# A change to a kernel

A Trainium2 kernel in Tile. Each change is traced through the code before it is run; then its result is given, and at the end why.

## The inputs

From the reference program:

~~~python
D_MODEL = 1024
BATCH = 1
SEQ = 256
DEPTH = 2
HEAD_DIM = 64
NSA_HEADS = 6
NSA_KV_GROUPS = 2
NSA_REP = NSA_HEADS // NSA_KV_GROUPS
N_BRANCH = 3
CMP_LEN = 32
CMP_STRIDE = 16
CMP_HIDDEN = 2 * HEAD_DIM
SEL_BLOCK = 64
SEL_TOP_N = 16
WINDOW = 512
NSA_Q_BLOCK = 32
MLA_HEADS = 5
MLA_Q_RANK = 256
MLA_KV_RANK = 128
MLA_NOPE_DIM = 64
MLA_ROPE_DIM = 32
MLA_V_DIM = 64
ATTN_Q_BLOCK = 128
RET_HEADS = 5
RET_CHUNK = 128
ROPE_THETA = 500000.0
PARTIAL_ROPE_DIM = HEAD_DIM // 4
RET_THETA = 10000.0
D_FF = 4 * D_MODEL
NORM_EPS = 1e-6
NEG_INF = -1e30
FORCE_SCORE = 1e9
NSA_Q_W = NSA_HEADS * HEAD_DIM
NSA_KV_W = NSA_KV_GROUPS * HEAD_DIM
NSA_GATE_W = NSA_HEADS * N_BRANCH
MLA_OUT_W = MLA_HEADS * MLA_V_DIM
RET_W = RET_HEADS * HEAD_DIM
MIX_WIDTH = NSA_Q_W + MLA_OUT_W + RET_W
IN_SIZES = (NSA_Q_W, NSA_KV_W, NSA_KV_W, NSA_KV_W, NSA_KV_W, NSA_KV_W, NSA_KV_W, NSA_GATE_W,
            MLA_Q_RANK, MLA_KV_RANK, MLA_ROPE_DIM, RET_W, RET_W, RET_W, RET_W)
CONV_K = 3
def setup_inputs(seed=0):
    out = dict(first_inputs(seed))
    for name, value in second_inputs(seed + 1).items():
        if name != "x":
            out[name + "_2"] = value
    return out
def setup_inputs(seed=0):
    import zlib
    import numpy as np
    out = dict(_drawn_inputs(seed))
    spreads = {}
    factors = {'cmp_pos_k': 8.0,
     'mla_q_norm': 8.0,
     'mla_kv_norm': 8.0,
     'ret_gn_gain': 6.011,
     'pool_scale_2': 3.314,
     'q_norm_w_2': 8.0,
     'k_norm_w_2': 8.0}
    for name, (base, spread) in spreads.items():
        noise = np.random.default_rng([zlib.crc32(name.encode()), seed]).standard_normal(out[name].shape)
        drawn = base * np.exp(spread * noise) if base else spread * noise
        out[name] = __import__('jax').numpy.asarray(drawn.astype(out[name].dtype))
    for name, factor in factors.items():
        out[name] = (out[name] * factor).astype(out[name].dtype)
    return out
~~~

## The kernel

This version passes the check below. Parts that the changes do not touch are left out, as marked.

~~~python
import math
from contextlib import ExitStack
import numpy as np
import concourse.bass as bass
import concourse.tile as tile
from concourse import mybir
F32 = mybir.dt.float32
F32R = mybir.dt.float32r
BF16 = mybir.dt.bfloat16
I32 = mybir.dt.int32
AF = mybir.ActivationFunctionType
OP = mybir.AluOpType
AX = mybir.AxisListType
D = 1024
S = 256
L = 2
KD = D // 128
FF1 = 4096
FF2 = 2816
EPS = 1e-6
HD = 64
ROPE = {"p": (0, 8), "m": (8, 16), "r": (24, 32), "q": (56, 8)}
NF = 64
def _in_cols():
    off = np.cumsum([0, 384, 128, 128, 128, 128, 128, 128, 18, 256, 128, 32, 320, 320, 320, 320])
    (nsa_q, k_cmp, v_cmp, k_slc, v_slc, k_win, v_win, gate, cq, ckv, kpe, rq, rk, rv, rg) = [
        np.arange(a, b) for a, b in zip(off[:-1], off[1:])]
    q = nsa_q.reshape(2, 3, 64).transpose(1, 0, 2).ravel()
    g = gate.reshape(2, 3, 3).transpose(2, 1, 0).ravel()
    chunks = {
        "nq": q,
        "nk": np.concatenate([k_slc, k_win, k_cmp]),
        "nv": np.concatenate([v_slc, v_win, v_cmp]),
        "mla": np.concatenate([cq, ckv, kpe, g]),
        "rq": rq, "rk": rk, "rv": rv, "rg": rg,
    }
    return chunks
IN1 = _in_cols()
def _in2_cols():
    c = {}
    c["pool"] = np.arange(0, 256)
    u, b, cc = np.arange(256, 512), np.arange(512, 768), np.arange(768, 1024)
    c["cv0"] = np.concatenate([u[:128], cc[:128]])
    c["cv1"] = np.concatenate([u[128:], cc[128:]])
    c["cb"] = b
    for i, n in enumerate("qkv"):
        c["a" + n] = np.arange(1024 + 512 * i, 1024 + 512 * (i + 1))
    g = 2560 + np.arange(3072).reshape(3, 8, 128)
    for m in range(0, 8, 2):
        for b in range(3):
            c[f"g{m}{b}"] = np.concatenate([g[b, m], g[b, m + 1]])
    return c
IN2 = _in2_cols()
def _blk(W, cols=None):
    if cols is not None:
        W = W[:, cols]
    K, N = W.shape
    return W.reshape(K // 128, 128, N)
def _slabs(name, K, n, kstep, nstep):
    out = []
    for c0 in range(0, n, nstep):
        for k0 in range(0, K // 128, kstep):
            out.append((name, k0, min(kstep, K // 128 - k0), c0, min(nstep, n - c0)))
    return out
def plan1():
    p = []
    for n in IN1:
        w = len(IN1[n])
        p += _slabs(n, D, w, 8 if w <= 256 else 4, w)
    p += _slabs("w_out", D, D, 2, D)
    p += _slabs("w_up", D, FF1, 8, 256)
    p += _slabs("w_down", FF1, D, 2, D)
    return p
def plan2():
    p = []
    for n in IN2:
        w = len(IN2[n])
        p += _slabs(n, D, w, 8 if w <= 256 else 4, w)
    p += _slabs("p", D, D, 8, 256)
    p += _slabs("w_out", D, D, 2, D)
    p += _slabs("gu", D, 2 * FF2, 8, 256)
    p += _slabs("w_down", FF2, D, 2, D)
    p += _slabs("ada", D, 6 * D, 4, 512)
    return p
def offsets(plan):
    o, at = {}, 0
    for s in plan:
        o[s] = at
        at += s[2] * 128 * s[4]
    return o, at
def pack(plan, mats):
    o, total = offsets(plan)
    out = np.empty(total, np.float32)
    for s in plan:
        name, k0, kk, c0, n = s
        a = mats[name][k0:k0 + kk, :, c0:c0 + n].transpose(1, 0, 2)
        out[o[s]:o[s] + a.size] = a.ravel()
    return out
def consts():
    c = {}
    c["ident"] = np.eye(128, dtype=np.float32)
    i = np.arange(128)
    c["mask"] = np.where(i[None, :] <= i[:, None], 0.0, -1e30).astype(np.float32)
# ... lines 104 to 116 left out
    bm = np.zeros((128, 2))
# ... lines 118 to 126 left out
    inv.append(np.power(np.float32(500000.0), -e, dtype=np.float32))
    c["inv"] = np.broadcast_to(np.concatenate(inv)[None], (128, 64))
    rc = np.zeros((128, 2, 256))
    for tt in range(2):
# ... lines 131 to 137 left out
def _cat(parts):
    o, at = {}, 0
    for k, v in parts.items():
        o[k] = (at, v.shape[1])
        at += v.shape[1]
    return np.ascontiguousarray(np.concatenate(list(parts.values()), axis=1)), o
def _fm(v):
    return np.ascontiguousarray(v.reshape(-1, 128).T)
def _rows(v):
    return np.broadcast_to(v.reshape(1, -1), (128, v.size))
SMALL1 = {"ln1": 8, "ln2": 8, "pos": 32, "w2": 128, "qn": 2, "kvn": 1}
SMALL2 = {"n1": 8, "n2": 8, "b": 48, "pw": 128, "ps": 2, "cw": 6, "qn": 64, "kn": 64}
def _soff(spec):
    o, at = {}, 0
    for k, n in spec.items():
        o[k] = (at, n)
        at += n
    return o, at
def host(inputs):
    I = {k: np.asarray(v) for k, v in inputs.items()}
    A = {}
# ... lines 159 to 163 left out
    A["c"] = _fm(I["c_2"].reshape(-1))
    out_rows = np.concatenate([np.arange(384).reshape(2, 3, 64).transpose(1, 0, 2).ravel(), np.arange(384, 1024)])
    for l in range(L):
        m = {}
# ... lines 168 to 172 left out
        A[f"w1_{l}"] = pack(plan1(), m)
        A[f"cw1_{l}"] = np.concatenate([I["cmp_w1_" + s][l].reshape(16, 128, 128).transpose(1, 0, 2).reshape(128, -1)
                                        for s in "kv"], axis=1)
        uq = _blk(I["mla_w_uq"][l]).transpose(1, 0, 2).reshape(128, -1)
        ukv = I["mla_w_ukv"][l].reshape(128, 5, 2, 64).transpose(0, 2, 1, 3).reshape(128, -1)
        A[f"mw_{l}"] = np.concatenate([uq, ukv], axis=1)
        sm = {
            "ln1": _fm(I["ln1_gain"][l]), "ln2": _fm(I["ln2_gain"][l]),
            "pos": np.concatenate([I["cmp_pos_" + s][l].reshape(16, 128).T for s in "kv"], axis=1),
            "w2": np.concatenate([I["cmp_w2_" + s][l] for s in "kv"], axis=1),
            "qn": _fm(I["mla_q_norm"][l]), "kvn": _fm(I["mla_kv_norm"][l]),
        }
        A[f"s1_{l}"], _ = _cat(sm)
        A[f"gn_{l}"] = I["ret_gn_gain"][l].reshape(1, 320)
        m = {}
        for n in IN2:
            m[n] = _blk(I["w_in_2"][l], IN2[n])
        m["p"] = _blk(np.concatenate([I["p_pool_2"][l], I["p_conv_2"][l], I["p_attn_2"][l]], axis=0))
        m["w_out"] = _blk(I["w_out_2"][l])
        gu = np.concatenate([I["w_gate_2"][l].reshape(D, -1, 1, 128), I["w_up_2"][l].reshape(D, -1, 1, 128)], axis=2)
        m["gu"] = _blk(gu.reshape(D, -1))
        m["w_down"] = _blk(I["w_down_2"][l])
# ... lines 195 to 197 left out
        cw = I["conv_w_2"][l].reshape(3, 2, 128).transpose(2, 1, 0).reshape(128, -1)
        sm = {
            "n1": _fm(I["norm1_w_2"][l]), "n2": _fm(I["norm2_w_2"][l]), "b": _fm(I["b_ada_2"][l]),
            "pw": pw, "ps": _fm(I["pool_scale_2"][l]), "cw": cw,
            "qn": _rows(I["q_norm_w_2"][l]), "kn": _rows(I["k_norm_w_2"][l]),
        }
        A[f"s2_{l}"], _ = _cat(sm)
        A[f"b2_{l}"] = I["b_ada_2"][l].reshape(1, 6 * D)
    return {k: np.ascontiguousarray(v) for k, v in A.items()}
class Net:
    def __init__(self, tc, ctx, A, out, dump=None):
        self.tc, self.nc, self.A, self.out = tc, tc.nc, A, out
        self.dump = dump or {}
        pool = lambda n, b, **k: ctx.enter_context(tc.tile_pool(name=n, bufs=b, **k))
        self.cp = pool("cp", 1)
        self.raw = pool("raw", 4)
        self.wp = pool("wp", 3)
        self.ap = pool("ap", 2)
        self.wk = pool("wk", 2)
        self.sm = pool("sm", 2)
        self.ps = pool("ps", 1, space=bass.MemoryType.PSUM)
        self.plans = {1: offsets(plan1())[0], 2: offsets(plan2())[0]}
    def c(self, shape, name):
        return self.wk.tile(shape, F32, name=name, tag="c", bufs=7)
    def big_const(self, k):
        a, n = self.o_cst[k]
        t = self.cp.tile([128, n], F32, name=k, tag="bigc")
        self.nc.sync.dma_start(t, self.A["cst"][:, a:a + n])
        return t
    def bank(self, tag):
        return self.ps.tile([128, 512], F32, name="ps_" + tag, tag=tag, bufs={"g": 4, "s": 3, "p": 1}[tag])
    def fetch(self, name, off, row, n):
        a = self.A[name]
        t = self.raw.tile([128, 2048], F32, name="raw")
        self.nc.sync.dma_start(t[:, :n], bass.AP(tensor=a.tensor, offset=a.offset + off, ap=[[row, 128], [1, n]]))
        return t
    def slab(self, b, l, key, split=True):
        name, k0, kk, c0, n = key
        raw = self.fetch(f"w{b}_{l}", self.plans[b][key], kk * n, kk * n)
        if not split:
            return raw[:, :kk * n].rearrange("p (k n) -> p k n", k=kk)
        hi = self.wp.tile([128, 2048], F32R, name="hi")
        lo = self.wp.tile([128, 2048], F32R, name="lo")
        self.split_sb(raw[:, :kk * n], hi[:, :kk * n], lo[:, :kk * n])
        v = lambda t: t[:, :kk * n].rearrange("p (k n) -> p k n", k=kk)
        return v(hi), v(lo)
    def split_sb(self, src, hi, lo):
        self.nc.scalar.activation(hi, src, AF.Copy)
        self.nc.vector.tensor_tensor(lo, src, hi.bitcast(F32), op=OP.subtract)
    def split_ps(self, ps, hi, lo, scale=None):
        if scale is None:
            self.nc.scalar.activation(hi, ps, AF.Copy)
            self.nc.vector.tensor_tensor(lo, ps, hi.bitcast(F32), op=OP.subtract)
        else:
            self.nc.scalar.activation(hi, ps, AF.Copy, scale=scale)
            self.nc.vector.scalar_tensor_tensor(lo, ps, scale, hi.bitcast(F32), op0=OP.mult, op1=OP.subtract)
    def mm3(self, out, l, r, start, stop):
        mm = self.nc.tensor.matmul
        mm(out, l[0], r[0], start=start, stop=False, skip_group_check=True)
        mm(out, l[0], r[1], start=False, stop=False, skip_group_check=True)
        mm(out, l[1], r[0], start=False, stop=stop, skip_group_check=True)
    def mm(self, out, l, r, start=True, stop=True):
        self.nc.tensor.matmul(out, l, r, start=start, stop=stop, skip_group_check=True)
    def pair(self, name, bufs=None):
        return [self.ap.tile([128, KD, S], F32R, name=name + s, tag="act" + s, bufs=bufs) for s in "hl"]
    def rsqrt(self, ms, n, scale, name):
        nc = self.nc
        v = self.sm.tile([128, 16], F32, name="rs_v")[:, :n]
        i = self.sm.tile([128, 16], I32, name="rs_i")[:, :n]
        y = self.sm.tile([128, 16], F32, name=name, bufs=4)[:, :n]
        a = self.sm.tile([128, 16], F32, name="rs_a")[:, :n]
        nc.vector.tensor_scalar(v, ms, scale, EPS, op0=OP.mult, op1=OP.add)
        nc.vector.tensor_scalar(i, v.bitcast(I32), 1, None, op0=OP.logical_shift_right)
        nc.vector.tensor_scalar(y.bitcast(I32), i, -1.0, 1597463007.0, op0=OP.mult, op1=OP.add)
        nc.vector.tensor_scalar(v, v, -0.5, None, op0=OP.mult)
        for _ in range(3):
            if n == 1:
                nc.vector.scalar_tensor_tensor(a, y, v, y, op0=OP.mult, op1=OP.mult)
            else:
                nc.vector.tensor_tensor(a, y, y, op=OP.mult)
                nc.vector.tensor_tensor(a, a, v, op=OP.mult)
            nc.vector.scalar_tensor_tensor(y, a, 1.5, y, op0=OP.add, op1=OP.mult)
        return y
    def rope(self, x, kind, t, nh, eng=None):
        e = eng or self.nc.vector
        off, nf = ROPE[kind]
        T = self.T
# ... lines 285 to 288 left out
        bv = b.rearrange("p (h two f) -> p h two f", h=nh, two=2)
        cc = T[:, t, None, 0:2, off:off + nf].to_broadcast([128, nh, 2, nf])
        ns = T[:, t, None, 2, off:off + nf].to_broadcast([128, nh, nf])
        s = T[:, t, None, 3, off:off + nf].to_broadcast([128, nh, nf])
        e.tensor_tensor(av, xv, cc, op=OP.mult)
        e.tensor_tensor(bv[:, :, 0], xv[:, :, 1], ns, op=OP.mult)
        e.tensor_tensor(bv[:, :, 1], xv[:, :, 0], s, op=OP.mult)
        e.tensor_tensor(xv, av, bv, op=OP.add)
    def setup(self):
        nc, A, cp = self.nc, self.A, self.cp
        self.x = cp.tile([128, 2, D], F32, name="x")
# ... lines 300 to 305 left out
        keep = cp.tile([128, split], F32, name="cst")
        at = o["decay"][0]
# ... lines 308 to 312 left out
        def C(k):
            a, n = o[k]
            return keep[:, a:a + n] if a < split else once[:, a - split:a - split + n]
        self.ident = C("ident")
        self.cneg = C("cneg").rearrange("p (t n) -> p t n", t=2)
        self.cok = C("cok").rearrange("p (t n) -> p t n", t=2)
        self.bm = C("bm")
        inv = C("inv")
        self.identb = cp.tile([128, 128], BF16, name="identb")
        self.maskb = cp.tile([128, 128], BF16, name="maskb")
        nc.vector.tensor_copy(self.identb, self.ident)
        nc.vector.tensor_copy(self.maskb, C("mask"))
        self.ones = cp.tile([128, 128], F32, name="ones")
        nc.vector.memset(self.ones, 1.0)
        posi = cp.tile([128, 2, 2], I32, name="posi")
# ... lines 328 to 330 left out
        pos = cp.tile([128, 2, 2], F32, name="posf")
        nc.vector.tensor_copy(pos, posi)
        wk = self.wk
        ang = wk.tile([128, 2, NF], F32, name="su0", tag="c", bufs=7)
        r = wk.tile([128, 2, NF], F32, name="su1", tag="c", bufs=7)
        k = wk.tile([128, 2, NF], F32, name="su2", tag="c", bufs=7)
# ... lines 337 to 349 left out
        pi = 3.1415925
        nc.vector.tensor_scalar(r, r, -pi, pi, op0=OP.max, op1=OP.min)
        self.T = cp.tile([128, 2, 4, NF], F32, name="T")
# ... lines 353 to 361 left out
        for l in range(L):
            for lst, nm, oo, nn in ((self.s1, "s1", o1, n1), (self.s2, "s2", o2, n2)):
                t = cp.tile([128, nn], F32, name=f"{nm}_{l}")
                nc.sync.dma_start(t, A[f"{nm}_{l}"])
                lst.append({k: t[:, a:a + n] for k, (a, n) in oo.items()})
        cv = cp.tile([128, 8], F32, name="cv")
        ct = cp.tile([128, 8], F32, name="ct")
        self.csil = cp.tile([128, 8], F32, name="csil")
        nc.sync.dma_start(cv, A["c"])
        nc.scalar.activation(ct, cv, AF.Tanh, scale=0.5)
        nc.vector.scalar_tensor_tensor(ct, ct, 1.0, cv, op0=OP.add, op1=OP.mult)
        nc.vector.tensor_scalar(self.csil, ct, 0.5, None, op0=OP.mult)
        self.kcb = cp.tile([128, 2, 16], F32, name="kcb")
        nc.vector.memset(self.kcb, 0.0)
        self.hid = cp.tile([128, 4, 2, 16], F32, name="hid")
        nc.vector.memset(self.hid, 0.0)
    def sumsq(self, t):
        ss = self.sm.tile([128, 2], F32, name="ss")
        junk = self.c([128, 512], "junk")
        for c in range(2):
            self.nc.scalar.activation(junk, self.x[:, t, c * 512:(c + 1) * 512], AF.Square, accum_out=ss[:, c:c + 1])
        s = self.sm.tile([128, 1], F32, name="ss1")
        self.nc.vector.tensor_tensor(s, ss[:, 0:1], ss[:, 1:2], op=OP.add)
        return s
    def rstd(self, t, name):
        return self.rsqrt(self.sumsq(t), 1, 1.0 / D, name)
    def raw_T(self, h, gain, t):
        nc = self.nc
        for c in range(2):
            p = self.bank("s").rearrange("p (k n) -> p k n", k=4)
            for k in range(4):
                nc.tensor.transpose(p[:, k], self.x[:, t, (c * 4 + k) * 128:(c * 4 + k + 1) * 128], self.ident)
            for k in range(4):
                kk = c * 4 + k
                sl = slice(t * 128, (t + 1) * 128)
                self.split_ps(p[:, k], h[0][:, kk, sl], h[1][:, kk, sl], scale=gain[:, kk:kk + 1])
    def mod_T(self, h, a, sh, rs, t):
        nc = self.nc
        xs = self.wk.tile([128, D], F32, name="xs", tag="qkT", bufs=1)
# ... lines 401 to 413 left out
    def gemm_tok(self, b, l, name, h, post):
        keys = [k for k in self.plans[b] if k[0] == name]
        n = keys[0][4]
        W = [(k, self.slab(b, l, k)) for k in keys]
        for t in range(2):
            p = self.bank("g")
            sl = slice(t * 128, (t + 1) * 128)
            for key, w in W:
                for k in range(key[2]):
                    kk = key[1] + k
                    self.mm3(p[:, :n], (h[0][:, kk, sl], h[1][:, kk, sl]), (w[0][:, k], w[1][:, k]),
                             kk == 0, kk == KD - 1)
            post(t, p)
    def gemm_feat(self, w, h, cols, out, start=True, stop=True):
        for k in range(KD):
            self.mm3(out, (w[0][:, k, cols], w[1][:, k, cols]), (h[0][:, k], h[1][:, k]), start and k == 0,
                     stop and k == KD - 1)
    def acc_tok(self):
        return [[self.bank("g") for _ in range(2)] for _ in range(2)]
    def down(self, acc, parts, first, last):
        for t in range(2):
            sl = slice(t * 128, (t + 1) * 128)
            for c in range(2):
                for i, (h, w) in enumerate(parts):
                    for k in range(2):
                        self.mm3(acc[t][c], (h[0][:, k, sl], h[1][:, k, sl]),
                                 (w[0][:, k, c * 512:(c + 1) * 512], w[1][:, k, c * 512:(c + 1) * 512]),
                                 first and i == 0 and k == 0, last and i == len(parts) - 1 and k == 1)
    def attn(self, units, O, gate=None, first=True, last=True, scale=None):
        nc = self.nc
        nu = len(units)
        nm = self.sm.tile([128, 2, 3], F32, name="nm")
        su = self.sm.tile([128, 2, 2], F32, name="su")
        P = self.wk.tile([128, 2, 384], F32, name="P", bufs=2)
        sc = []
        for u, (q, k, v, row) in enumerate(units):
            p = self.bank("s")
            self.mm(p[:, 0:128], q[:, 0:128], k[:, 0:128], True, False)
            self.mm(p[:, 0:128], self.identb, self.maskb, False, True)
            self.mm(p[:, 128:384], q[:, 128:256], k, True, False)
            self.mm(p[:, 256:384], self.identb, self.maskb, False, True)
            nc.vector.tensor_reduce(nm[:, u], p[:, 0:384].rearrange("p (b n) -> p b n", b=3), axis=AX.X, op=OP.max,
                                    negate=True)
            sc.append(p)
        nc.vector.tensor_tensor(nm[:, :nu, 1], nm[:, :nu, 1], nm[:, :nu, 2], op=OP.min)
        for u, p in enumerate(sc):
            nc.scalar.activation(P[:, u, 0:128], p[:, 0:128], AF.Exp, bias=nm[:, u, 0:1], accum_out=su[:, 0, u:u + 1])
            nc.scalar.activation(P[:, u, 128:384], p[:, 128:384], AF.Exp, bias=nm[:, u, 1:2],
                                 accum_out=su[:, 1, u:u + 1])
        r = self.sm.tile([128, 2, 2], F32, name="rr")
        nc.vector.tensor_scalar(r[:, :, :nu], su[:, :, :nu], 1e-30, None, op0=OP.max)
        nc.vector.reciprocal(r[:, :, :nu], r[:, :, :nu])
        if gate is not None:
            nc.vector.tensor_tensor(r[:, :, :nu], r[:, :, :nu], gate, op=OP.mult)
        for u, (q, k, v, row) in enumerate(units):
            nc.vector.tensor_scalar(P[:, u, 0:128], P[:, u, 0:128], r[:, 0, u:u + 1], None, op0=OP.mult)
            nc.vector.tensor_scalar(P[:, u, 128:384], P[:, u, 128:384], r[:, 1, u:u + 1], None, op0=OP.mult)
            pt = self.bank("p")
            for j in range(3):
                nc.tensor.transpose(pt[:, j * 128:(j + 1) * 128], P[:, u, j * 128:(j + 1) * 128], self.ident)
            PT = self.wk.tile([128, 384], F32, name="PT", bufs=2)
            nc.scalar.activation(PT, pt[:, :384], AF.Copy)
            self.mm(O[row:row + 64, 0:256], v[0], PT[:, 0:256], first, False)
            self.mm(O[row:row + 64, 128:256], v[1], PT[:, 256:384], False, last)
    def mod_begin(self, l):
        cp = self.cp
        m = {
            "fm": cp.tile([128, 32], F32, name=f"modfm{l}"),
            "g1": cp.tile([128, D], F32, name="g1b", tag="g1b"),
            "g2": cp.tile([128, D], F32, name="g2b", tag="g2b"),
        }
        return m
    def mod_chunk(self, l, m, ch):
# ... lines 487 to 489 left out
        for half in range(2):
            w = self.slab(2, l, ("ada", half * 4, 4, ch * 512, 512), split=False)
            for k in range(4):
                kk = half * 4 + k
                cs = self.csil[:, kk:kk + 1]
                if kk == 0:
                    nc.vector.tensor_scalar(acc, w[:, k], cs, None, op0=OP.mult)
                else:
                    nc.vector.scalar_tensor_tensor(acc, w[:, k], cs, acc, op0=OP.mult, op1=OP.add)
        p = self.bank("p")
        if piece in (2, 5):
            dst = m["g1" if piece == 2 else "g2"][:, c0:c0 + 512]
            a = self.A[f"b2_{l}"]
            nc.sync.dma_start(dst, bass.AP(tensor=a.tensor, offset=a.offset + ch * 512, ap=[[0, 128], [1, 512]]))
            self.mm(p, self.ones, acc)
            nc.vector.tensor_tensor(dst, p, dst, op=OP.add)
        else:
            for j in range(4):
                self.mm(p[:, j:j + 1], acc[:, j * 128:(j + 1) * 128], self.ones[:, 0:1])
            i = {0: 0, 1: 1, 3: 2, 4: 3}[piece] * 8 + c0 // 128
            nc.vector.tensor_tensor(m["fm"][:, i:i + 4], p[:, 0:4], self.s2[l]["b"][:, ch * 4:ch * 4 + 4], op=OP.add)
    def mod_end(self, l, m):
        nc = self.nc
        s = self.s2[l]
        a = self.cp.tile([128, 2, 8], F32, name=f"moda{l}")
        fm = m["fm"].rearrange("p (i k) -> p i k", i=4)
        for i, n in ((0, "n1"), (1, "n2")):
            nc.vector.scalar_tensor_tensor(a[:, i], fm[:, 2 * i + 1], 1.0, s[n], op0=OP.add, op1=OP.mult)
        m["a1"], m["a2"], m["sh1"], m["sh2"] = a[:, 0], a[:, 1], fm[:, 0], fm[:, 2]
    def layer1(self, l, fill):
        nc, wk, s = self.nc, self.wk, self.s1[l]
        x = self.x
        h = self.pair("h")
        rs = []
        for t in range(2):
            self.raw_T(h, s["ln1"], t)
            rs.append(self.rstd(t, "rst"))
        mix = self.pair("mix")
        ts = lambda t: slice(t * 128, (t + 1) * 128)
        qkT = wk.tile([128, 5, S], F32, name="qkT", bufs=1)
        qT, kT = qkT[:, 0:3], qkT[:, 3:5]
        nv = wk.tile([128, 2, 256], F32, name="nv", bufs=1)
        X = [self.c([128, 2, 128], f"X{kv}") for kv in range(2)]
        G = wk.tile([128, 2, 18], F32, name="G", bufs=1)
        def post_nq(t, p):
            a = self.c([128, 384], "nq")
            nc.scalar.activation(a, p[:, :384], AF.Copy, scale=rs[t])
            self.rope(a.rearrange("p (h d) -> p h d", d=HD)[:, :, 0:16], "p", t, 6)
            pt = self.bank("p").rearrange("p (k n) -> p k n", k=4)
            for j in range(3):
                nc.tensor.transpose(pt[:, j], a[:, j * 128:(j + 1) * 128], self.ident)
            nc.scalar.activation(qT[:, :, ts(t)], pt[:, 0:3], AF.Copy, scale=0.125)
        def pairs_T(a, kv, t):
            pt = self.bank("p").rearrange("p (k n) -> p k n", k=4)
            two = self.c([128, 2, 2, 64], "two")
            av = a.rearrange("p (g d) -> p g d", g=2)
            for z in range(2):
                nc.gpsimd.tensor_copy(two[:, :, z], av)
            for g in range(2):
                nc.tensor.transpose(pt[:, g], two[:, g].rearrange("p z d -> p (z d)"), self.ident)
            for lp in range(2):
                pr = slice(lp * 64, lp * 64 + 64)
                src = pt[pr, 0:2].rearrange("p g (m two) -> p g m two", two=2)[:, :, :, lp]
                (nc.vector.tensor_copy if lp else nc.scalar.copy)(X[kv][pr, :, t * 64:(t + 1) * 64], src)
        def post_nk(t, p):
            a = self.c([128, 384], "nk")
            nc.scalar.activation(a, p[:, :384], AF.Copy, scale=rs[t])
            self.rope(a.rearrange("p (h d) -> p h d", d=HD)[:, :, 0:16], "p", t, 6)
            pt = self.bank("p").rearrange("p (k n) -> p k n", k=4)
            for j in range(2):
                nc.tensor.transpose(pt[:, j], a[:, j * 128:(j + 1) * 128], self.ident)
            nc.vector.tensor_copy(kT[:, :, ts(t)], pt[:, 0:2])
            pairs_T(a[:, 256:384], 0, t)
        def post_nv(t, p):
            nc.scalar.activation(nv[:, t], p[:, :256], AF.Copy, scale=rs[t])
            a = self.c([128, 128], "vcmp")
            nc.scalar.activation(a, p[:, 256:384], AF.Copy, scale=rs[t])
            pairs_T(a, 1, t)
        self.gemm_tok(1, l, "nq", h, post_nq)
        self.gemm_tok(1, l, "nk", h, post_nk)
        self.gemm_tok(1, l, "nv", h, post_nv)
        mqT = wk.tile([96, 5, S], F32, name="mqT", bufs=1)
        mkT = wk.tile([96, 5, S], F32, name="mkT", bufs=1)
        mv = wk.tile([128, 2, 320], F32, name="mv", bufs=1)
        mw = self.fetch(f"mw_{l}", 0, 1600, 1600)
        uq = mw[:, :960].rearrange("p (k n) -> p k n", k=2)
        ukv = mw[:, 960:1600]
        def post_mla(t, p):
            a = self.c([128, 434], "mla")
            nc.scalar.activation(a, p[:, :434], AF.Copy, scale=rs[t])
            nc.scalar.activation(G[:, t], a[:, 416:434], AF.Tanh, scale=0.5)
            nc.vector.tensor_scalar(G[:, t], G[:, t], 0.5, 0.5, op0=OP.mult, op1=OP.add)
            ms = self.sm.tile([128, 2], F32, name="mss")
            junk = self.c([128, 512], "junk")
            nc.scalar.activation(junk[:, :256], a[:, 0:256], AF.Square, accum_out=ms[:, 0:1])
            nc.scalar.activation(junk[:, 256:384], a[:, 256:384], AF.Square, accum_out=ms[:, 1:2])
            nc.vector.tensor_scalar(ms[:, 0:1], ms[:, 0:1], 0.5, None, op0=OP.mult)
            r = self.rsqrt(ms, 2, 1.0 / 128, "mrs")
            rq = self.sm.tile([128, 1], F32, name="mrq")
            nc.vector.tensor_scalar(rq, r[:, 0:1], 96.0 ** -0.5, None, op0=OP.mult)
            self.rope(a[:, None, 384:416], "m", t, 1)
            pt = self.bank("p").rearrange("p (k n) -> p k n", k=4)
            cT = self.c([128, 3, 128], "cT")
            for j in range(3):
                nc.tensor.transpose(pt[:, j], a[:, j * 128:(j + 1) * 128], self.ident)
                gain = s["qn"][:, j:j + 1] if j < 2 else s["kvn"]
                nc.scalar.activation(cT[:, j], pt[:, j], AF.Copy, scale=gain)
            q = self.c([128, 5, 96], "mq")
            pq = self.bank("s")
            for j in range(2):
                self.mm(pq[:, :480], cT[:, j], uq[:, j], j == 0, j == 1)
            nc.scalar.activation(q, pq[:, :480].rearrange("p (h d) -> p h d", h=5), AF.Copy, scale=rq)
            self.rope(q[:, :, 64:96], "m", t, 5)
            k = self.c([128, 5, 96], "mk")
            pk = self.bank("s")
            self.mm(pk[:, :320], cT[:, 2], ukv[:, 0:320])
            nc.scalar.activation(k[:, :, 0:64], pk[:, :320].rearrange("p (h d) -> p h d", h=5), AF.Copy,
                                 scale=r[:, 1:2])
            nc.gpsimd.tensor_copy(k[:, :, 64:96], a[:, None, 384:416].to_broadcast([128, 5, 32]))
            pv = self.bank("s")
            self.mm(pv[:, :320], cT[:, 2], ukv[:, 320:640])
            nc.vector.tensor_scalar(mv[:, t], pv[:, :320], r[:, 1:2], None, op0=OP.mult)
            for src, dst in ((q, mqT), (k, mkT)):
                for h0 in (0, 3):
                    n = min(3, 5 - h0)
                    pt = self.bank("p").rearrange("p (k n) -> p k n", k=4)
                    for j in range(n):
                        nc.tensor.transpose(pt[:96, j], src[:, h0 + j], self.ident)
                    nc.vector.tensor_copy(dst[:, h0:h0 + n, ts(t)], pt[:96, 0:n])
        self.gemm_tok(1, l, "mla", h, post_mla)
        hp = self.bank("s")
        for kv in range(2):
            cw = self.fetch(f"cw1_{l}", kv * 2048, 4096, 2048).rearrange("p (j n) -> p j n", j=16)
            XX = self.c([128, 2, 2, 128], "XX")
            for z in range(2):
                at = (kv * 2 + z) * 8
                pos = s["pos"][:, None, at:at + 8].to_broadcast([128, 32, 8])
                nc.vector.tensor_tensor(XX[:, z].rearrange("p g (n j) -> p (g n) j", j=8),
                                        X[kv].rearrange("p g (n j) -> p (g n) j", j=8), pos, op=OP.add)
            for j in range(16):
                z, jj = divmod(j, 8)
                rhs = XX[:, z].rearrange("p g (n j) -> p g n j", j=8)[:, :, z:z + 15, jj]
                self.mm(hp[:, kv * 32:kv * 32 + 30], cw[:, j], rhs, j == 0, j == 15)
        g0 = self.c([128, 2, 2, 15], "ge0")
        g1 = self.c([128, 2, 2, 15], "ge1")
        hv = hp[:, 0:64].rearrange("p (kv n) -> p kv n", kv=2)[:, :, 0:30].rearrange("p kv (g n) -> p kv g n", g=2)
        for kv in range(2):
            nc.scalar.copy(g0[:, kv], hv[:, kv])
        nc.vector.tensor_tensor(g1, g0, g0, op=OP.mult)
        nc.vector.tensor_scalar(g1, g1, 0.044715, 1.0, op0=OP.mult, op1=OP.add)
        nc.vector.tensor_tensor(g1, g1, g0, op=OP.mult)
        nc.scalar.activation(g1, g1, AF.Tanh, scale=math.sqrt(2 / math.pi))
        nc.vector.tensor_scalar(g1, g1, 0.5, 0.5, op0=OP.mult, op1=OP.add)
        for kv in range(2):
            nc.vector.tensor_tensor(self.hid[:, kv, :, 0:15], g1[:, kv], g0[:, kv], op=OP.mult)
        nc.vector.tensor_copy(self.hid[:, 2:4], self.hid[:, None, 1].to_broadcast([128, 2, 2, 16]))
        kp = self.bank("p")
        for g in range(2):
# ... lines 648 to 650 left out
        vcb = self.c([96, 2, 64], "vcb")
        for g in range(2):
            nc.vector.tensor_scalar(vcb[:, g], kp[0:96, 64:128], self.bm[0:96, g:g + 1], None, op0=OP.mult)
        sp = self.bank("s")
        for t in range(2):
            for r in range(3):
                at = (t * 3 + r) * 32
                self.mm(sp[:, at:at + 32], qT[:, r, ts(t)], self.kcb.rearrange("p g n -> p (g n)"))
        sc = self.c([128, 2, 6, 16], "sc")
        mx = self.sm.tile([128, 2, 6], F32, name="cmx")
        for t in range(2):
            nc.vector.tensor_tensor(sc[:, t], sp[:, t * 96:(t + 1) * 96].rearrange("p (h n) -> p h n", h=6),
                                    self.cneg[:, t, None].to_broadcast([128, 6, 16]), op=OP.add)
        nc.vector.tensor_reduce(mx, sc, axis=AX.X, op=OP.max)
        scf, mxf = sc.rearrange("p t h n -> p (t h) n"), mx.rearrange("p t h -> p (t h)")
        bc = lambda a: a[:, :, None].to_broadcast([128, 12, 16])
        nc.vector.tensor_tensor(scf, scf, bc(mxf), op=OP.subtract)
        nc.scalar.activation(sc, sc, AF.Exp)
        for t in range(2):
            nc.vector.tensor_tensor(sc[:, t], sc[:, t], self.cok[:, t, None].to_broadcast([128, 6, 16]), op=OP.mult)
        nc.vector.tensor_reduce(mx, sc, axis=AX.X, op=OP.add)
        nc.vector.tensor_scalar(mx, mx, 1e-30, None, op0=OP.max)
        nc.vector.reciprocal(mx, mx)
        nc.vector.tensor_tensor(mx, mx, G[:, :, 0:6], op=OP.mult)
        nc.vector.tensor_tensor(scf, scf, bc(mxf), op=OP.mult)
        pt = self.bank("p")
        for t in range(2):
            nc.tensor.transpose(pt[0:96, ts(t)], sc[:, t].rearrange("p h n -> p (h n)"), self.ident)
        pcT = self.c([96, S], "pcT")
        nc.scalar.copy(pcT, pt[0:96, 0:S])
        vcf = vcb.rearrange("p g d -> p (g d)")
        for r in range(3):
            O = self.bank("s")
            self.mm(O[:, 0:S], vcf[r * 32:(r + 1) * 32, :], pcT[r * 32:(r + 1) * 32], True, False)
            for br in range(2):
                units = []
                for g in range(2):
                    v = [nv[:, t, br * 128 + g * 64:br * 128 + g * 64 + 64] for t in range(2)]
                    units.append((qT[g * 64:(g + 1) * 64, r], kT[g * 64:(g + 1) * 64, br], v, g * 64))
                at = (br + 1) * 6 + r * 2
                self.attn(units, O, gate=G[:, :, at:at + 2], first=False, last=br == 1)
            self.split_ps(O[:, 0:S], mix[0][:, r], mix[1][:, r])
        for h0 in (0, 2, 4):
            O = self.bank("s")
            n = min(2, 5 - h0)
            units = []
            for u in range(n):
                hh = h0 + u
                v = [mv[:, t, hh * 64:(hh + 1) * 64] for t in range(2)]
                units.append((mqT[:, hh], mkT[:, hh], v, u * 64))
            self.attn(units, O)
            pr = slice(0, n * 64)
            self.split_ps(O[pr, 0:S], mix[0][pr, 3 + h0 // 2], mix[1][pr, 3 + h0 // 2])
        rt = wk.tile([128, 2, 3, S], F32, name="rt", bufs=1)
        rT = {"rq": rt[:, 0], "rk": rt[:, 1]}
        rv = wk.tile([128, 2, 320], F32, name="rv", bufs=1)
        gg = wk.tile([128, 2, 320], F32, name="gg", bufs=1)
        gn = self.c([128, 320], "gn")
        a = self.A[f"gn_{l}"]
        nc.sync.dma_start(gn, bass.AP(tensor=a.tensor, offset=a.offset, ap=[[0, 128], [1, 320]]))
        def post_r(n):
            def post(t, p):
                a = self.c([128, 320], n)
                nc.scalar.activation(a, p[:, :320], AF.Copy, scale=rs[t])
                self.rope(a.rearrange("p (h d) -> p h d", d=HD), "r", t, 5)
                pt = self.bank("p").rearrange("p (k n) -> p k n", k=4)
                for j in range(3):
                    w = min(128, 320 - j * 128)
                    nc.tensor.transpose(pt[:w, j], a[:, j * 128:j * 128 + w], self.ident)
                nc.vector.tensor_copy(rT[n][:, 0:2, ts(t)], pt[:, 0:2])
                nc.scalar.copy(rT[n][0:64, 2, ts(t)], pt[0:64, 2])
            return post
        def post_rv(t, p):
            nc.scalar.activation(rv[:, t], p[:, :320], AF.Copy, scale=rs[t])
        def post_rg(t, p):
            th, gs = self.c([128, 320], "th"), self.c([128, 320], "gs")
            nc.scalar.activation(gs, p[:, :320], AF.Copy, scale=rs[t])
            nc.scalar.activation(th, gs, AF.Tanh, scale=0.5)
            nc.vector.scalar_tensor_tensor(th, th, 1.0, gs, op0=OP.add, op1=OP.mult)
            nc.vector.scalar_tensor_tensor(gg[:, t], th, 0.5, gn, op0=OP.mult, op1=OP.mult)
        self.gemm_tok(1, l, "rq", h, post_r("rq"))
        self.gemm_tok(1, l, "rk", h, post_r("rk"))
        self.gemm_tok(1, l, "rv", h, post_rv)
        self.gemm_tok(1, l, "rg", h, post_rg)
        ro = [self.bank("s") for _ in range(2)]
        for hh in range(5):
            row, j = (hh % 2) * 64, hh // 2
            q, k = rT["rq"][row:row + 64, j], rT["rk"][row:row + 64, j]
            sp = self.bank("p")
            self.mm(sp[:, 0:256], k[:, 0:128], q)
            self.mm(sp[:, 256:384], k[:, 128:256], q[:, 128:256])
            sd = wk.tile([128, 384], F32, name="sd", tag="PT", bufs=2)
# ... lines 743 to 748 left out
        for t in range(2):
            st = self.sm.tile([128, 5, 6], F32, name="st")
            mvr = self.sm.tile([128, 5, 2], F32, name="mvr")
            for hh in range(5):
                nc.vector.bn_stats(st[:, hh], ro[t][:, hh * 64:(hh + 1) * 64])
                nc.vector.bn_aggr(mvr[:, hh], st[:, hh])
            r5 = self.rsqrt(mvr[:, :, 1], 5, 1.0, "r5")
            y = self.c([128, 384], "ry")
            nc.gpsimd.memset(y[:, 0:64], 0.0)
            for hh in range(5):
                o = slice(hh * 64, (hh + 1) * 64)
# ... lines 760 to 763 left out
            for j in range(3):
                nc.tensor.transpose(pt[:, j], y[:, j * 128:(j + 1) * 128], self.ident)
            self.split_ps(pt[64:128, 0], mix[0][64:128, 5, ts(t)], mix[1][64:128, 5, ts(t)])
            self.split_ps(pt[:, 1:3], mix[0][:, 6:8, ts(t)], mix[1][:, 6:8, ts(t)])
        acc = self.acc_tok()
        W = [self.slab(1, l, ("w_out", k0, 2, 0, D)) for k0 in (0, 2)]
# ... lines 770 to 776 left out
        for t in range(2):
# ... lines 778 to 782 left out
            q = self.sm.tile([128, 1], F32, name="rsq")
# ... lines 784 to 788 left out
        for u in range(nu):
# ... lines 790 to 794 left out
            hid = [self.ap.tile([128, 2, S], F32R, name="hid" + z, bufs=2) for z in "hl"]
# ... lines 796 to 810 left out
    def between(self):
        nc = self.nc
        fg = self.wk.tile([128, D], F32, name="xs", tag="qkT", bufs=1)
        a = self.A["fg"]
        nc.sync.dma_start(fg, bass.AP(tensor=a.tensor, offset=a.offset, ap=[[0, 128], [1, D]]))
        for t in range(2):
            r = self.rstd(t, "rst")
            nc.vector.scalar_tensor_tensor(self.x[:, t], self.x[:, t], r, fg, op0=OP.mult, op1=OP.mult)
    def layer2(self, l, m, fill):
        nc, wk, s, x = self.nc, self.wk, self.s2[l], self.x
        ts = lambda t: slice(t * 128, (t + 1) * 128)
# ... lines 822 to 825 left out
        T = {n: wk.tile([128, 4, S], F32, name=n + "a", tag="m" + n + "T", bufs=1) for n in "qk"}
        av = wk.tile([128, 2, 512], F32, name="av", tag="rt", bufs=1)
        def post_qk(n):
            def post(t, p):
# ... lines 830 to 832 left out
                ss = self.sm.tile([128, 8], F32, name="qss")
# ... lines 834 to 847 left out
        for j in range(4):
            O = self.bank("s")
# ... lines 850 to 856 left out
        def feat2(name):
            w = self.slab(2, l, (name, 0, 8, 0, 256))
            p = self.bank("g")
            for i in range(2):
                self.gemm_feat(w, h, slice(i * 128, (i + 1) * 128), p[:, i * S:(i + 1) * S])
            return p.rearrange("p (i n) -> p i n", i=2)
        p = feat2("pool")
        cs = lambda n: self.c([128, 2, 272], n)
        U, B = cs("U"), cs("B")
        PP = self.c([128, 2, S], "PP")
# ... lines 867 to 890 left out
            self.split_ps(p[:, i], y[0][:, i], y[1][:, i], scale=s["ps"][:, i:i + 1])
        cvs = []
        cw = s["cw"].rearrange("p (i k) -> p i k", i=2)
# ... lines 894 to 909 left out
        for mm in range(0, 8, 2):
# ... lines 911 to 928 left out
            mg = [self.ap.tile([128, 2, S], F32R, name="hid" + z, bufs=2) for z in "hl"]
# ... lines 930 to 944 left out
        for u in range(nu):
            hid = [self.ap.tile([128, 2, S], F32R, name="hid" + z, bufs=2) for z in "hl"]
# ... lines 947 to 963 left out
    def residual(self, acc, g):
        nc = self.nc
        for t in range(2):
            for c in range(2):
                cs = slice(c * 512, (c + 1) * 512)
                tmp = self.c([128, 512], "rtmp")
                nc.vector.tensor_tensor(tmp, acc[t][c], g[:, cs], op=OP.mult)
                nc.vector.tensor_tensor(self.x[:, t, cs], tmp, self.x[:, t, cs], op=OP.add)
# ... lines 972 to 991 left out
def build(tc, A, out, dump=None):
    with ExitStack() as ctx:
        Net(tc, ctx, A, out, dump).run()
def kernel(**inputs):
    import concourse.bacc as bacc
    from concourse.bass_utils import run_bass_kernel_spmd
    arrays = host(inputs)
    nc = bacc.Bacc("TRN2", target_bir_lowering=False, num_devices=1)
    A = {k: nc.dram_tensor(f"in_{k}", v.shape, mybir.dt.from_np(v.dtype), kind="ExternalInput").ap()
         for k, v in arrays.items()}
    out = nc.dram_tensor("out_0_dram", (S, D), F32, kind="ExternalOutput").ap()
    with tile.TileContext(nc) as tc:
        build(tc, A, out)
    r = run_bass_kernel_spmd(nc, [{f"in_{k}": v for k, v in arrays.items()}], core_ids=[0])
    return r.results[0]["out_0_dram"].reshape(1, S, D)
~~~

## The check

Each version is built for the chip and then run in the instruction-level simulator with its race detector on. The run must end, and the outputs must be finite and agree with the reference within bounds. A version can fail by a data race, a semaphore race, a deadlock, NaN or inf, wrong values, a read of memory that it has not written, or a refusal by the build. The simulator fills memory that was never written with NaN and refuses most reads of bytes that still belong to an earlier tile. Tile gives a tile its slot at its first write; tiles of one tag take their slots in the order in which the code first writes them, while other ready work may be reordered; a deadlock over slots is found when the kernel is built. The race detector takes semaphore waits and drains, with what follows from them, as order. Queue order serves between TensorE's matmuls and transposes, except in the row-tile case below; on another engine it does not order a compute instruction's write after an earlier compute instruction's read, whatever the distance. It also counts as data races, when nothing orders them, two engines on one PSUM bank and 32-partition quadrant, reads included; two matmuls from different row tiles of one tiling mode into one bank and quadrant; and two Pool instructions in which different Q7 cores both read or both write the same 16 partitions, the cores being counted from each operand's start partition. A wait on an engine's compute instruction covers its earlier compute instructions. Most reads of SBUF or PSUM bytes last written under another tensor's name are refused, padding included.

## Change 1, to the kernel above

~~~diff
--- before.py
+++ after.py
@@ -30,8 +30,8 @@
     chunks = {
         "nq": q,
         "nk": np.concatenate([k_slc, k_win, k_cmp]),
-        "nv": np.concatenate([v_slc, v_win, v_cmp]),
-        "mla": np.concatenate([cq, ckv, kpe, g]),
+        "nv": np.concatenate([v_slc, v_win, v_cmp, g]),
+        "mla": np.concatenate([cq, ckv, kpe]),
         "rq": rq, "rk": rk, "rv": rv, "rg": rg,
     }
     return chunks
@@ -225,7 +225,7 @@
         self.nc.sync.dma_start(t, self.A["cst"][:, a:a + n])
         return t
     def bank(self, tag):
-        return self.ps.tile([128, 512], F32, name="ps_" + tag, tag=tag, bufs={"g": 4, "s": 3, "p": 1}[tag])
+        return self.ps.tile([128, 512], F32, name="ps_" + tag, tag="b", bufs=8)
     def fetch(self, name, off, row, n):
         a = self.A[name]
         t = self.raw.tile([128, 2048], F32, name="raw")
@@ -562,12 +562,87 @@
             pairs_T(a[:, 256:384], 0, t)
         def post_nv(t, p):
             nc.scalar.activation(nv[:, t], p[:, :256], AF.Copy, scale=rs[t])
-            a = self.c([128, 128], "vcmp")
-            nc.scalar.activation(a, p[:, 256:384], AF.Copy, scale=rs[t])
-            pairs_T(a, 1, t)
+            a = self.c([128, 146], "vcmp")
+            nc.scalar.activation(a, p[:, 256:402], AF.Copy, scale=rs[t])
+            pairs_T(a[:, 0:128], 1, t)
+            nc.scalar.activation(G[:, t], a[:, 128:146], AF.Tanh, scale=0.5)
+            nc.vector.tensor_scalar(G[:, t], G[:, t], 0.5, 0.5, op0=OP.mult, op1=OP.add)
         self.gemm_tok(1, l, "nq", h, post_nq)
         self.gemm_tok(1, l, "nk", h, post_nk)
         self.gemm_tok(1, l, "nv", h, post_nv)
+        hp = self.bank("s")
+        for kv in range(2):
+            cw = self.fetch(f"cw1_{l}", kv * 2048, 4096, 2048).rearrange("p (j n) -> p j n", j=16)
+            XX = self.c([128, 2, 2, 128], "XX")
+            for z in range(2):
+                at = (kv * 2 + z) * 8
+                pos = s["pos"][:, None, at:at + 8].to_broadcast([128, 32, 8])
+                nc.vector.tensor_tensor(XX[:, z].rearrange("p g (n j) -> p (g n) j", j=8),
+                                        X[kv].rearrange("p g (n j) -> p (g n) j", j=8), pos, op=OP.add)
+            for j in range(16):
+                z, jj = divmod(j, 8)
+                rhs = XX[:, z].rearrange("p g (n j) -> p g n j", j=8)[:, :, z:z + 15, jj]
+                self.mm(hp[:, kv * 32:kv * 32 + 30], cw[:, j], rhs, j == 0, j == 15)
+        g0 = self.c([128, 2, 2, 15], "ge0")
+        g1 = self.c([128, 2, 2, 15], "ge1")
+        hv = hp[:, 0:64].rearrange("p (kv n) -> p kv n", kv=2)[:, :, 0:30].rearrange("p kv (g n) -> p kv g n", g=2)
+        for kv in range(2):
+            nc.scalar.copy(g0[:, kv], hv[:, kv])
+        nc.vector.tensor_tensor(g1, g0, g0, op=OP.mult)
+        nc.vector.tensor_scalar(g1, g1, 0.044715, 1.0, op0=OP.mult, op1=OP.add)
+        nc.vector.tensor_tensor(g1, g1, g0, op=OP.mult)
+        nc.scalar.activation(g1, g1, AF.Tanh, scale=math.sqrt(2 / math.pi))
+        nc.vector.tensor_scalar(g1, g1, 0.5, 0.5, op0=OP.mult, op1=OP.add)
+        for kv in range(2):
+            nc.vector.tensor_tensor(self.hid[:, kv, :, 0:15], g1[:, kv], g0[:, kv], op=OP.mult)
+        nc.vector.tensor_copy(self.hid[:, 2:4], self.hid[:, None, 1].to_broadcast([128, 2, 2, 16]))
+        kp = self.bank("p")
+        for g in range(2):
+            self.mm(kp[g * 64:(g + 1) * 64, 0:16], s["w2"][:, 0:64], self.hid[:, 0, g])
+            nc.scalar.copy(self.kcb[g * 64:(g + 1) * 64, g], kp[g * 64:(g + 1) * 64, 0:16])
+        self.mm(kp[0:96, 64:128], self.hid[:, 1:4].rearrange("p r g n -> p (r g n)"), s["w2"][:, 64:128])
+        vcb = self.c([96, 2, 64], "vcb")
+        for g in range(2):
+            nc.vector.tensor_scalar(vcb[:, g], kp[0:96, 64:128], self.bm[0:96, g:g + 1], None, op0=OP.mult)
+        sp = self.bank("s")
+        for t in range(2):
+            for r in range(3):
+                at = (t * 3 + r) * 32
+                self.mm(sp[:, at:at + 32], qT[:, r, ts(t)], self.kcb.rearrange("p g n -> p (g n)"))
+        sc = self.c([128, 2, 6, 16], "sc")
+        mx = self.sm.tile([128, 2, 6], F32, name="cmx")
+        for t in range(2):
+            nc.vector.tensor_tensor(sc[:, t], sp[:, t * 96:(t + 1) * 96].rearrange("p (h n) -> p h n", h=6),
+                                    self.cneg[:, t, None].to_broadcast([128, 6, 16]), op=OP.add)
+        nc.vector.tensor_reduce(mx, sc, axis=AX.X, op=OP.max)
+        scf, mxf = sc.rearrange("p t h n -> p (t h) n"), mx.rearrange("p t h -> p (t h)")
+        bc = lambda a: a[:, :, None].to_broadcast([128, 12, 16])
+        nc.vector.tensor_tensor(scf, scf, bc(mxf), op=OP.subtract)
+        nc.scalar.activation(sc, sc, AF.Exp)
+        for t in range(2):
+            nc.vector.tensor_tensor(sc[:, t], sc[:, t], self.cok[:, t, None].to_broadcast([128, 6, 16]), op=OP.mult)
+        nc.vector.tensor_reduce(mx, sc, axis=AX.X, op=OP.add)
+        nc.vector.tensor_scalar(mx, mx, 1e-30, None, op0=OP.max)
+        nc.vector.reciprocal(mx, mx)
+        nc.vector.tensor_tensor(mx, mx, G[:, :, 0:6], op=OP.mult)
+        nc.vector.tensor_tensor(scf, scf, bc(mxf), op=OP.mult)
+        pt = self.bank("p")
+        for t in range(2):
+            nc.tensor.transpose(pt[0:96, ts(t)], sc[:, t].rearrange("p h n -> p (h n)"), self.ident)
+        pcT = self.c([96, S], "pcT")
+        nc.scalar.copy(pcT, pt[0:96, 0:S])
+        vcf = vcb.rearrange("p g d -> p (g d)")
+        for r in range(3):
+            O = self.bank("s")
+            self.mm(O[:, 0:S], vcf[r * 32:(r + 1) * 32, :], pcT[r * 32:(r + 1) * 32], True, False)
+            for br in range(2):
+                units = []
+                for g in range(2):
+                    v = [nv[:, t, br * 128 + g * 64:br * 128 + g * 64 + 64] for t in range(2)]
+                    units.append((qT[g * 64:(g + 1) * 64, r], kT[g * 64:(g + 1) * 64, br], v, g * 64))
+                at = (br + 1) * 6 + r * 2
+                self.attn(units, O, gate=G[:, :, at:at + 2], first=False, last=br == 1)
+            self.split_ps(O[:, 0:S], mix[0][:, r], mix[1][:, r])
         mqT = wk.tile([96, 5, S], F32, name="mqT", bufs=1)
         mkT = wk.tile([96, 5, S], F32, name="mkT", bufs=1)
         mv = wk.tile([128, 2, 320], F32, name="mv", bufs=1)
@@ -575,10 +650,8 @@
         uq = mw[:, :960].rearrange("p (k n) -> p k n", k=2)
         ukv = mw[:, 960:1600]
         def post_mla(t, p):
-            a = self.c([128, 434], "mla")
-            nc.scalar.activation(a, p[:, :434], AF.Copy, scale=rs[t])
-            nc.scalar.activation(G[:, t], a[:, 416:434], AF.Tanh, scale=0.5)
-            nc.vector.tensor_scalar(G[:, t], G[:, t], 0.5, 0.5, op0=OP.mult, op1=OP.add)
+            a = self.c([128, 416], "mla")
+            nc.scalar.activation(a, p[:, :416], AF.Copy, scale=rs[t])
             ms = self.sm.tile([128, 2], F32, name="mss")
             junk = self.c([128, 512], "junk")
             nc.scalar.activation(junk[:, :256], a[:, 0:256], AF.Square, accum_out=ms[:, 0:1])
@@ -617,79 +690,6 @@
                         nc.tensor.transpose(pt[:96, j], src[:, h0 + j], self.ident)
                     nc.vector.tensor_copy(dst[:, h0:h0 + n, ts(t)], pt[:96, 0:n])
         self.gemm_tok(1, l, "mla", h, post_mla)
-        hp = self.bank("s")
-        for kv in range(2):
-            cw = self.fetch(f"cw1_{l}", kv * 2048, 4096, 2048).rearrange("p (j n) -> p j n", j=16)
-            XX = self.c([128, 2, 2, 128], "XX")
-            for z in range(2):
-                at = (kv * 2 + z) * 8
-                pos = s["pos"][:, None, at:at + 8].to_broadcast([128, 32, 8])
-                nc.vector.tensor_tensor(XX[:, z].rearrange("p g (n j) -> p (g n) j", j=8),
-                                        X[kv].rearrange("p g (n j) -> p (g n) j", j=8), pos, op=OP.add)
-            for j in range(16):
-                z, jj = divmod(j, 8)
-                rhs = XX[:, z].rearrange("p g (n j) -> p g n j", j=8)[:, :, z:z + 15, jj]
-                self.mm(hp[:, kv * 32:kv * 32 + 30], cw[:, j], rhs, j == 0, j == 15)
-        g0 = self.c([128, 2, 2, 15], "ge0")
-        g1 = self.c([128, 2, 2, 15], "ge1")
-        hv = hp[:, 0:64].rearrange("p (kv n) -> p kv n", kv=2)[:, :, 0:30].rearrange("p kv (g n) -> p kv g n", g=2)
-        for kv in range(2):
-            nc.scalar.copy(g0[:, kv], hv[:, kv])
-        nc.vector.tensor_tensor(g1, g0, g0, op=OP.mult)
-        nc.vector.tensor_scalar(g1, g1, 0.044715, 1.0, op0=OP.mult, op1=OP.add)
-        nc.vector.tensor_tensor(g1, g1, g0, op=OP.mult)
-        nc.scalar.activation(g1, g1, AF.Tanh, scale=math.sqrt(2 / math.pi))
-        nc.vector.tensor_scalar(g1, g1, 0.5, 0.5, op0=OP.mult, op1=OP.add)
-        for kv in range(2):
-            nc.vector.tensor_tensor(self.hid[:, kv, :, 0:15], g1[:, kv], g0[:, kv], op=OP.mult)
-        nc.vector.tensor_copy(self.hid[:, 2:4], self.hid[:, None, 1].to_broadcast([128, 2, 2, 16]))
-        kp = self.bank("p")
-        for g in range(2):
-            self.mm(kp[g * 64:(g + 1) * 64, 0:16], s["w2"][:, 0:64], self.hid[:, 0, g])
-            nc.scalar.copy(self.kcb[g * 64:(g + 1) * 64, g], kp[g * 64:(g + 1) * 64, 0:16])
-        self.mm(kp[0:96, 64:128], self.hid[:, 1:4].rearrange("p r g n -> p (r g n)"), s["w2"][:, 64:128])
-        vcb = self.c([96, 2, 64], "vcb")
-        for g in range(2):
-            nc.vector.tensor_scalar(vcb[:, g], kp[0:96, 64:128], self.bm[0:96, g:g + 1], None, op0=OP.mult)
-        sp = self.bank("s")
-        for t in range(2):
-            for r in range(3):
-                at = (t * 3 + r) * 32
-                self.mm(sp[:, at:at + 32], qT[:, r, ts(t)], self.kcb.rearrange("p g n -> p (g n)"))
-        sc = self.c([128, 2, 6, 16], "sc")
-        mx = self.sm.tile([128, 2, 6], F32, name="cmx")
-        for t in range(2):
-            nc.vector.tensor_tensor(sc[:, t], sp[:, t * 96:(t + 1) * 96].rearrange("p (h n) -> p h n", h=6),
-                                    self.cneg[:, t, None].to_broadcast([128, 6, 16]), op=OP.add)
-        nc.vector.tensor_reduce(mx, sc, axis=AX.X, op=OP.max)
-        scf, mxf = sc.rearrange("p t h n -> p (t h) n"), mx.rearrange("p t h -> p (t h)")
-        bc = lambda a: a[:, :, None].to_broadcast([128, 12, 16])
-        nc.vector.tensor_tensor(scf, scf, bc(mxf), op=OP.subtract)
-        nc.scalar.activation(sc, sc, AF.Exp)
-        for t in range(2):
-            nc.vector.tensor_tensor(sc[:, t], sc[:, t], self.cok[:, t, None].to_broadcast([128, 6, 16]), op=OP.mult)
-        nc.vector.tensor_reduce(mx, sc, axis=AX.X, op=OP.add)
-        nc.vector.tensor_scalar(mx, mx, 1e-30, None, op0=OP.max)
-        nc.vector.reciprocal(mx, mx)
-        nc.vector.tensor_tensor(mx, mx, G[:, :, 0:6], op=OP.mult)
-        nc.vector.tensor_tensor(scf, scf, bc(mxf), op=OP.mult)
-        pt = self.bank("p")
-        for t in range(2):
-            nc.tensor.transpose(pt[0:96, ts(t)], sc[:, t].rearrange("p h n -> p (h n)"), self.ident)
-        pcT = self.c([96, S], "pcT")
-        nc.scalar.copy(pcT, pt[0:96, 0:S])
-        vcf = vcb.rearrange("p g d -> p (g d)")
-        for r in range(3):
-            O = self.bank("s")
-            self.mm(O[:, 0:S], vcf[r * 32:(r + 1) * 32, :], pcT[r * 32:(r + 1) * 32], True, False)
-            for br in range(2):
-                units = []
-                for g in range(2):
-                    v = [nv[:, t, br * 128 + g * 64:br * 128 + g * 64 + 64] for t in range(2)]
-                    units.append((qT[g * 64:(g + 1) * 64, r], kT[g * 64:(g + 1) * 64, br], v, g * 64))
-                at = (br + 1) * 6 + r * 2
-                self.attn(units, O, gate=G[:, :, at:at + 2], first=False, last=br == 1)
-            self.split_ps(O[:, 0:S], mix[0][:, r], mix[1][:, r])
         for h0 in (0, 2, 4):
             O = self.bank("s")
             n = min(2, 5 - h0)
~~~

### Trace

1. The hunks in order.
 - `_in_cols`: the 18 gate columns `g` move from the end of `"mla"` to the end of `"nv"`. Widths become nv 402 (was 384) and mla 416 (was 434).
 - `bank`: the PSUM tags `g` (4), `s` (3) and `p` (1) become one tag `"b"` with `bufs=8`.
 - `post_nv`: `vcmp` grows to `[128, 146]`, the evacuation reads `p[:, 256:402]`, and `G[:, t]` is written here.
 - After the nv gemm: the compression block and the three-`r` selection/window attention are inserted. They touch `hp`, `kp`, `sp`, `pt`, `O`, `XX`, `ge0`, `ge1`, `vcb`, `sc`, `pcT`, `kcb`, `hid` and `mix[.][:, 0:3]`.
 - `post_mla`: the tile becomes `[128, 416]` and the two gate lines go.
 - The old copy of the moved block is deleted.

2. Column layout. `"nv"` is v_slc 128, v_win 128, v_cmp 128, g 18, so v_cmp is at 256:384 and g at 384:402. `post_nv` copies 256:402 into `a`, so v_cmp is `a[:, 0:128]` and the gate is `a[:, 128:146]`, 18 columns into `G[:, t]` of width 18. `"mla"` is 256+128+32 = 416. The squares read 0:256 and 256:384, and rope reads 384:416. No printed line reads column 416 or later of mla. The order inside `g` is unchanged, so `G[:, :, 0:6]` and `at = (br + 1) * 6 + r * 2` keep their meaning.

3. Do packing and slab reading agree? Both widths exceed 256, so `_slabs` takes kstep 4 and gives two slabs per chunk. Elements per partition are 4*402 = 1608 and 4*416 = 1664, under the 2048 of `raw`, `hi` and `lo`. `pack` and `self.plans` both derive from `plan1()`, so offsets move together. The host lines that fill `m` for layer 1 are left out; `plan1` itself takes its names and widths from `IN1`. The matmul output `p[:, :402]` is 1608 bytes, inside one 2 KiB bank.

4. PSUM capacity. Eight tiles of `[128, 512]` F32 are 8*2048 = 16384 bytes per partition. The Trainium skill's PSUM page gives 8 banks of 2 KiB, so the pool fills PSUM exactly, as 4+3+1 did.

5. Can the merged tag deadlock? The question is whether slots are taken in rotation or from whatever is free. In rotation, four long-lived `acc_tok` banks would block a ninth allocation. The old code gives the test: with 3 `s` slots, `O` is first written by `self.mm(O[:, 0:S], vcf...)`, then `attn` for br=0 takes two more, and `attn` for br=1 takes another two while `O` is still open. Rotation would have handed the br=1 unit the slot of `O`, whose last write comes after, and that code could not have built. Slots therefore come from the free ones.

6. Live count in code order. In code order at most 4 `g`, 3 `s` and 1 `p` are live at one point, so at most 8 together. The moved block itself: `hp` is dead after `g0`, `kp` after `vcb`, `sp` after `sc`, `pt` after `pcT`. In the r loop the live banks are `O` with two score banks and later `O` with one `pt`, three at most; the first, middle and last trips are alike. During `post_mla`: `p`, `pt`, `pq`, `pk`, `pv` and the later `pt` follow one another, each read out before the next is opened, so one at a time.

7. Does the single first-write order across former tags create a cycle? Take the earliest instruction in code order not yet placed. Every tile of `"b"` written before it belongs to earlier code, and every access before it is placed, so tiles dead in code order are released. By step 6 at most 7 others remain live when it opens a bank. It can always go ahead. The same argument covers `c`, whose order is also code order.

8. Tag `c`, 7 slots. In `post_nv`: `X0`, `X1`, `a`, `two`, four. In compression: `X0`, `X1`, `XX` for kv=0, then `XX` for kv=1, then `ge0`, `ge1`, `vcb`, `sc`, `pcT`; never more than 5. In `post_mla` the old peak included `X0` and `X1`; now the two X tiles are dead beforehand, so it falls. The slot size is not raised by `[128, 146]`, since `XX` is already 512 wide.

9. Other pools. `raw` has 4 slots. The two `cw` fetches come before `mw`, each dead after its 16 matmuls. Then `mw` is held with two mla slabs: 3. `wp` has 3 slots and holds two mla slabs. `G`, `nv`, `qkT` and `mix` keep their tiles and lifetimes.

10. Who writes what the moved block reads? `X[0]` is written by `post_nk`, `X[1]` by `post_nv`, both halves via `t * 64:(t + 1) * 64` for t=0,1 and both `lp`. `qT` comes from `post_nq` and `kT` from `post_nk`. `nv[:, t]` and `G[:, t]` come from `post_nv` for both t. `kcb` and `hid` were cleared in setup, and their written regions are the same as before. `mix` is created before the gemms. Nothing in the block reads `mqT`, `mkT`, `mv` or `mw`.

11. PSUM bytes read but unwritten in a reused bank? Banks now change role, so stale contents differ. `hv` takes columns 0:30 and 32:62, exactly those the matmuls write. `sp` reads 0:192, six writes of 32. `kp` reads 0:16 per half and 64:128 on 96 rows. `pt[0:96, 0:256]` is fully written. `post_nv` reads 0:402. All are covered.

12. Accumulation bits. Could a reused bank carry set bits into a new group? The page on PSUM says a start matmul clears the whole bank over the quadrants written. `O` opens with start True over all 128 rows, and the `attn` adds follow with `first=False`. The MLA `O` starts each 64-row half by itself. The 16-step `hp` groups run one after the other, so the second start clears only finished bits. `gemm_tok` starts at `kk == 0`. The retention lines 743-748 are left out.

13. Row tiles and bank conflicts. `vcf[r*32:...]` is a K=32 matmul and `qT[g*64:...]` a K=64 one. Could merged slots put two different row tiles in one bank unordered? Two scores of one `attn` sit in two live tiles, hence two banks. A reused bank waits for its former tile's release, which follows the reader (the `Exp` activation, the `split_ps` pair), which itself waited on the matmul. The new neighbour pair across former tags, for instance an `s` bank read by ACT and VectorE then written as `g`, passes through that same release.

14. Engine legality. The new Tanh reads SBUF and writes SBUF; the VectorE `tensor_scalar` on `G` is in place. GpSimd in `pairs_T` reads `a[:, 0:128]`, an SBUF slice that still splits as `(g d)` with g=2. The `a` accesses are ordered by tile tracking: the 146-column copy writes before both readers.

15. Forecast. The riskiest change is the single tag `"b"` holding four accumulators beside short-lived banks. It closes on the live bound 4+3+1 = 8 together with the free-slot behaviour that the `O`/`attn` pattern shows. The moved gate closes on `a[:, 128:146]`. What remains is the unprinted code, and the expectation is a pass.

Verdict before the run: it passes the check (chance of passing: 88 in 100).

### Result

The version passed the check.

## Why change 1 passed

A near version read memory that it had not written, or went out of bounds:

~~~text
RuntimeError: Attempt to read data for sbuf tensor G_238 (id: 53) accessed memory that's uninitialized
~~~

From that version to this one:

~~~diff
--- before.py
+++ after.py
@@ -31,6 +31,6 @@
         "nq": q,
         "nk": np.concatenate([k_slc, k_win, k_cmp]),
-        "nv": np.concatenate([v_slc, v_win, v_cmp]),
-        "mla": np.concatenate([cq, ckv, kpe, g]),
+        "nv": np.concatenate([v_slc, v_win, v_cmp, g]),
+        "mla": np.concatenate([cq, ckv, kpe]),
         "rq": rq, "rk": rk, "rv": rv, "rg": rg,
     }
@@ -563,7 +563,9 @@
         def post_nv(t, p):
             nc.scalar.activation(nv[:, t], p[:, :256], AF.Copy, scale=rs[t])
-            a = self.c([128, 128], "vcmp")
-            nc.scalar.activation(a, p[:, 256:384], AF.Copy, scale=rs[t])
-            pairs_T(a, 1, t)
+            a = self.c([128, 146], "vcmp")
+            nc.scalar.activation(a, p[:, 256:402], AF.Copy, scale=rs[t])
+            pairs_T(a[:, 0:128], 1, t)
+            nc.scalar.activation(G[:, t], a[:, 128:146], AF.Tanh, scale=0.5)
+            nc.vector.tensor_scalar(G[:, t], G[:, t], 0.5, 0.5, op0=OP.mult, op1=OP.add)
         self.gemm_tok(1, l, "nq", h, post_nq)
         self.gemm_tok(1, l, "nk", h, post_nk)
@@ -649,8 +651,6 @@
         ukv = mw[:, 960:1600]
         def post_mla(t, p):
-            a = self.c([128, 434], "mla")
-            nc.scalar.activation(a, p[:, :434], AF.Copy, scale=rs[t])
-            nc.scalar.activation(G[:, t], a[:, 416:434], AF.Tanh, scale=0.5)
-            nc.vector.tensor_scalar(G[:, t], G[:, t], 0.5, 0.5, op0=OP.mult, op1=OP.add)
+            a = self.c([128, 416], "mla")
+            nc.scalar.activation(a, p[:, :416], AF.Copy, scale=rs[t])
             ms = self.sm.tile([128, 2], F32, name="mss")
             junk = self.c([128, 512], "junk")
~~~

The change moves the compression and attention block ahead of `post_mla`, and that block reads the gates in `nc.vector.tensor_tensor(mx, mx, G[:, :, 0:6], op=OP.mult)` and in `gate=G[:, :, at:at + 2]`. In the kernel before the change, `G` was written in `post_mla`, and `self.gemm_tok(1, l, "mla", h, post_mla)` stood before the block. The near version moved the block but left the gate columns and the write of `G` in mla. Its message, a read of uninitialized `G_238`, fits the first of those reads; the read is likely that one, since the message names only the tensor.

This version places `g` at the end of `"nv"`, columns 384:402, and writes `G[:, t]` from `a[:, 128:146]` in `post_nv` for both `t`. `self.gemm_tok(1, l, "nv", h, post_nv)` precedes every read. The deciding rule comes from the code and the message: Tile orders a read after writes already issued and cannot order it after a write that comes later in the code.

The single PSUM tag holds because eight banks of 2 KiB fit, and in code order at most 4 + 3 + 1 = 8 of its tiles are live at one point. The lines that differ from the near version leave `bank` alone, and that version got past the build to a failing read.

On a chip. No chip run of this version is shown, and a pass in the simulator leaves that open.

The trace in hindsight. The forecast was right. Step 10 decided it: `G[:, t]` comes from `post_nv` for both `t` before the moved block reads it, with step 2 confirming 384:402 and `a[:, 128:146]`. One detail is false: step 9 says that `G`, `nv`, `qkT` and `mix` keep their lifetimes, but the last reads of `G`, `nv` and `qkT` now come before `post_mla`, and `G` and `mix` are first written earlier; this did no harm. The pass settles the doubts on the merged tag in steps 5 to 7 at the build, and those on the stale PSUM contents in step 11 for the simulator only. Step 5 inferred free-slot allocation from the old `O` and `attn` pattern, a sound inference. Steps 3 and 12 name left-out lines, the filling of `m` in `host` and the retention lines; step 7 argued about code order without the unprinted fill calls.

To carry over. When a block is moved ahead of another stage, list each tile it reads and find the call that writes it; where the writer is the stage that was passed, check that the write, its source columns and the packed weight columns moved together.
